# A change to a kernel

A Trainium2 kernel in raw Bass. Each change is traced through the code before it is run; then its result is given, and at the end why.

## The inputs

From the reference program:

~~~python
D_MODEL = 1024
BATCH = 1
SEQ = 256
DEPTH = 1
CTX_LEN = 256
GRID_W = 64
GDN_HEADS = 8
GDN_DK = 64
GDN_DV = 64
SSD_HEADS = 8
SSD_HEADDIM = 64
SSD_GROUPS = 2
SSD_STATE = 128
CONV_W = 5
CHUNK = 64
N_EXPERTS = 32
TOP_K = 4
D_EXPERT = 1024
SWIGLU_LIMIT = 7.0
SWIGLU_ALPHA = 1.702
MOE_BLOCK = 256
EPS = 1e-6
GDN_QK = GDN_HEADS * GDN_DK
GDN_V = GDN_HEADS * GDN_DV
GDN_CONV_CH = 2 * GDN_QK + GDN_V
GDN_COLS = GDN_CONV_CH + GDN_V + 4 * GDN_HEADS
SSD_INNER = SSD_HEADS * SSD_HEADDIM
SSD_BC = SSD_GROUPS * SSD_STATE
SSD_CONV_CH = SSD_INNER + 2 * SSD_BC
SSD_COLS = SSD_CONV_CH + SSD_INNER + 2 * SSD_HEADS
IN_COLS = GDN_COLS + SSD_COLS
D_MIX = GDN_V + SSD_INNER
kernel_name = "hybrid_gdn_ssd_moe_diffusion_layer"
~~~

The reference program's inputs, by name, type and shape:

~~~text
x: float32 [1, 256, 1024]
c: float32 [1, 1024]
ctx: float32 [1, 256, 1024]
c_ctx: float32 [1024]
w_ada: float32 [1, 1024, 6144]
b_ada: float32 [1, 6144]
norm_pre_mix: float32 [1, 1024]
norm_post_mix: float32 [1, 1024]
norm_pre_ffn: float32 [1, 1024]
norm_post_ffn: float32 [1, 1024]
w_in: float32 [1, 1024, 3632]
gdn_conv_w: float32 [1, 5, 1536]
gdn_A_log: float32 [1, 2, 8]
gdn_dt_bias: float32 [1, 2, 8]
gdn_norm_w: float32 [1, 64]
ssd_conv_w: float32 [1, 5, 1024]
ssd_conv_b: float32 [1, 1024]
ssd_A_log: float32 [1, 2, 8]
ssd_dt_bias: float32 [1, 2, 8]
ssd_D: float32 [1, 8]
ssd_norm_w: float32 [1, 512]
w_out: float32 [1, 1024, 1024]
w_router: float32 [1, 1024, 32]
b_router: float32 [1, 32]
w_gate: float32 [1, 32, 1024, 1024]
b_gate: float32 [1, 32, 1024]
w_up: float32 [1, 32, 1024, 1024]
b_up: float32 [1, 32, 1024]
w_down: float32 [1, 32, 1024, 1024]
b_down: float32 [1, 32, 1024]
~~~

## The kernel

This version passes the check below. Parts that the changes do not touch are left out, as marked.

~~~python
from contextlib import ExitStack
import concourse.bass as bass
from concourse import mybir
F32 = mybir.dt.float32
BF16 = mybir.dt.bfloat16
I32 = mybir.dt.int32
ALU = mybir.AluOpType
ACT = mybir.ActivationFunctionType
AX = mybir.AxisListType
P = 128
D = 1024
KT = D // P
CTX = SEQ = 256
ROWS, GRID_W = 4, 64
H = 8
C = 64
NT = 4
# ... lines 18 to 26 left out
LEVELS = (2, 4, 8, 16, 32)
# ... lines 28 to 34 left out
FM = ([("k", i, True) for i in range(4)] + [("q", i, False) for i in range(4)]
      + [("v", i, True) for i in range(4)] + [("xs", i, True) for i in range(4)]
      + [("b", i, True) for i in range(2)] + [("c", i, False) for i in range(2)])
NFM = len(FM)
NKQ = 8
TURNED = []
for _i in range(NKQ, NFM):
    if FM[_i][0] in ("v", "xs", "b"):
        TURNED.append(_i)
    if NKQ + 2 <= _i < NKQ + 6:
# ... lines 45 to 50 stand in the diff
    for name, n in (("ident", 128), ("pick", 2), ("eps", 1), ("lnq", 1), ("zero", 1),
                    ("tri", 256), ("neg", 256), ("same", 128), ("row", 256),
                    ("qmask", 5 * 256), ("rowb", 128),
                    ("before", 128), ("ones", 128), ("slots", 128), ("iota32", 32),
                    ("eye96", 32)):
        CONSTS[name] = (at, n)
# ... lines 57 to 59 left out
NFIRST = CONSTS["tri"][0]
# ... lines 61 to 65 left out
class Lane:
# ... lines 67 to 72 left out
    def mark(self, *step):
        self.n += 1
        if step:
            key = (self.name,) + step
            assert self.book.new.get(key, (self.sem_name,))[0] == self.sem_name, step
            self.book.new[key] = (self.sem_name, self.n)
        return self.sem, 1
    def own(self):
        return self.sem, self.n if self.turn is None else self.turn * self.per + self.n
    def at(self, who, *step, back=0, turn=None):
        name, value = self.book.old.get((who,) + step) or self.book.new.get((who,) + step) or (f"{who}_dry", 1)
        assert self.book.dry or (who,) + step in self.book.old, (who, step)
        if name in self.book.per_old:
            value = ((self.turn if turn is None else turn) - back) * self.book.per_old[name] + value
        return self.sems(name), value
# ... lines 88 to 94 left out
def view(ap, *dims):
    names = "abcdef"[:len(dims)]
    if len(dims) == 1:
        return ap
    return ap.rearrange(f"p ({' '.join(names)}) -> p {' '.join(names)}",
                        **{n: d for n, d in zip(names[:-1], dims[:-1])})
def lay_out_sbuf():
    at = {}
    def put(base, *items):
        for name, n in items:
            assert name not in at
            at[name] = (base, n)
            base += n
        assert base <= ARENA, (base, items)
        return base
# ... lines 110 to 113 left out
    g = put(ops, ("ada", 2 * 4096), ("modp", 4 * 512), ("modq", 512), ("nrm", 6 * 512), ("wsm", 384))
    late = ops + 14336
    assert g <= late
    put(late, ("xmT", KT * 768), ("win", 3 * 1024), ("pad", 2 * 520), ("conv", 2 * 512), ("xh", D), ("sc", 256))
    g = put(ops, ("MT", 2 * 2048), ("attnT", 2048), ("DT", 4 * 512))
    assert g == at["modp"][0]
    g = put(g, ("X0", 1024), ("XT0", 1024), ("Q", 1024), ("XTf", 2048), ("Xn", 512), ("Tn", 512))
    assert g == late
    put(g, ("kdS", 4096), ("US", 4096), ("WT", 2048), ("keG", 4 * 512))
    free = CONSTS["qmask"][0]
# ... lines 124 to 130 stand in the diff
    at["ahead1"] = (at["h"][0], 4096)
    e = put(e, ("ahead0", 4096), ("ring", PIECES * 4096))
    assert at["ahead2"][0] + 4096 == at["h"][0] and at["ahead1"][0] + 4096 == at["route"][0]
    put(at["ring"][0] + 3 * 4096, ("wout", KT * D), ("yt", 4 * 512), ("mixT", KT * 256))
    assert at["wout"][0] >= at["O"][0] + 1024 and at["yt"][0] >= at["kdS"][0] + 8192
    e = put(CONSTS["tri"][0], ("bst", D), ("b_part01", D), ("wr", 256))
    assert e <= CONSTS["before"][0]
    put(CONSTS["tri"][0], ("hid", 4 * 512))
    put(CONSTS["tri"][0], ("passed", BLOCKS * 32))
# ... lines 140 to 144 left out
AT = lay_out_sbuf()
def layer_program(nc, book, x, ctx, consts, cc, b_ada, w_ada, wfm, wz, wsm, cols, small, wrow, w_out, w_router,
                  w_gate, w_up, w_down, b_gate, b_up, b_down, out):
    stack = ExitStack()
    with stack:
        arena = stack.enter_context(nc.sbuf_tensor("arena", [P, ARENA], F32))
        intab = stack.enter_context(nc.sbuf_tensor("intab", [1, 112], I32))
        ps = [stack.enter_context(nc.psum_tensor(f"bank{i}", [P, 512], F32))[:, :] for i in range(8)]
# ... lines 153 to 157 left out
        def area(name, lo=0, n=None):
            base, size = AT[name]
            n = size - lo if n is None else n
            assert lo + n <= size, name
            return arena[:, base + lo:base + lo + n]
        def const(name, lo=0, n=None):
            base, size = CONSTS[name]
            return area("const", base + lo, size - lo if n is None else n)
        ident = const("ident")
# ... lines 167 to 169 left out
        eye64, eye32, group = area("eye64"), area("eye32"), area("group")
        qmask = view(const("qmask"), 5, 2, 128)
# ... lines 172 to 178 left out
        dskip, gnw = area("small", 64, 8), area("small", 72, 64)
# ... lines 180 to 186 left out
        zs = view(area("z"), 4, 512)
# ... lines 188 to 239 left out
        MT = view(area("MT"), 2, 32, C)
        X0, XT0, Q = (view(area(n), 2, 16, 32) for n in ("X0", "XT0", "Q"))
        XTf = view(area("XTf"), 32, C)
        Xn, Tn = (view(area(n), 16, 32) for n in ("Xn", "Tn"))
        keG = view(area("keG"), 4, H, C)
        WT = [view(area("WT", 1024 * t, 1024) if t < 2 else area("kT", 1024 * (t - 2), 1024), 4, 2, 128) for t in range(NT)]
        attnT = view(area("attnT"), 2, 2, H, C)
        Z8, Y8 = (view(area(n), 4, 8, 8) for n in ("Z8", "Y8"))
# ... lines 248 to 253 stand in the diff
        tric = view(area("tric"), 2, C)
        steps = ([view(area("attnT", 512 * G, 512), H, C) for G in range(4)] + [view(area("Q", 512 * G, 512), H, C) for G in range(2)]
# ... lines 256 to 262 stand in the diff
        SSt = view(area("Q"), 2, 512)
        mix = view(area("mix"), 2, D)
# ... lines 265 to 269 left out
        dskip_eye = area("XT0", 512, 512)
# ... lines 271 to 345 left out
        def _(sp):
# ... lines 347 to 390 left out
            for i in range(3, NFM):
# ... lines 392 to 396 left out
                    load_ada(use)
            L.stage("proj")
# ... lines 399 to 405 stand in the diff
            load("wout0", wout[:, 0:4], w_out_v[:, 0:4])
            for m, b in enumerate((b_gate, b_up, b_down)):
# ... lines 408 to 414 left out
            def piece(n, first, expert):
                m, c = order[n]
                place = (PIECES * first + n) % PLACES
                src = halves[m][bass.ds(expert, 1), c].rearrange("e p n -> p (e n)")
                sp.dma_start(places[place], src).then_inc(sems(f"in_place{place}"), 16)
# ... lines 420 to 472 left out
        def _(pe):
# ... lines 474 to 510 left out
            def z_of(m, t, half):
# ... lines 512 to 516 left out
                base = 256 + 256 * m + 128 * t
# ... lines 518 to 522 left out
            def small_products():
# ... lines 524 to 527 left out
                for part in range(2):
                    for k in range(KT):
                        g = k % 4
                        dst = view(ps[2 + part][32 * g:32 * g + 32, :], 2, 256)
# ... lines 532 to 580 left out
            def fm(i):
# ... lines 582 to 587 left out
                for k in range(KT):
# ... lines 589 to 592 left out
                    dst = ps[i % 2][:, 0:512 if both else 256]
                    if both:
                        dst = view(dst, 2, 256)
# ... lines 596 to 599 left out
            def norms():
                for i in range(NKQ):
# ... lines 602 to 605 left out
                    bk = ps[(2, 6, 4, 5)[i % 4]]
                    mm(bk[:, 0:w], const("same"), norm_of(i), start=True, stop=True).then_inc(*L.mark("ssq", i))
            def turn(i):
# ... lines 609 to 612 left out
                src = kT[:, j] if kind == "k" else bT[:, j] if kind == "b" else conv[:, i % 2]
# ... lines 614 to 624 left out
            def gram(t):
                if t == 3:
                    pe.wait_ge(*L.at("dve", "rel", 5))
                first = gram_bank[t]
# ... lines 629 to 678 left out
            L.stage("delta")
            def unit(b, u):
                return b[:, 128 * u:128 * u + 128]
# ... lines 682 to 702 stand in the diff
                pe.wait_ge(*L.at("dve", "Q", b))
                for u in range(16):
                    for d in range(2):
                        for hh in range(2):
                            r = quarter(2 * hh + d)
                            last = mm(ps[4 + b][r, 32 * u:32 * u + 32], XT0[r, d, u, :], Q[r, d, u, :], start=True, stop=True)
                last.then_inc(*L.mark("XQ", b))
                if b == 0:
                    pe.wait_ge(*L.at("dve", "MT", 5))
                for d in range(2):
                    for u in range(16):
                        for i in range(4):
                            r = quarter(i)
                            last = mm(ps[6 + d][r, 32 * u:32 * u + 32], Q[r, d, u, :], XT0[r, d, u, :], start=True, stop=True)
                last.then_inc(*L.mark("QX", b))
            def last_product(b):
                pe.wait_ge(*L.at("act", "Xn", b))
                for u in range(16):
                    for d in range(2):
                        other = slice(32 - 32 * d, 64 - 32 * d)
                        for hh in range(2):
                            from_, to = quarter(2 * hh + d), quarter(2 * hh + 1 - d)
                            last = mm(ps[4 + b][to, 32 * u:32 * u + 32], MT[from_, b, 16 * d + u, other], Xn[from_, u, :],
                                      start=True, stop=True)
                last.then_inc(*L.mark("T", b))
# ... lines 728 to 735 stand in the diff
                        for hh in range(2):
                            from_, to = quarter(2 * hh + 1 - d), quarter(2 * hh + d)
# ... lines 738 to 752 stand in the diff
                            for par in range(2):
                                for half in range(2):
                                    r = slice(64 * half, 64 * half + 64)
                                    last = mm(ps[half][64 * par:64 * par + 64, 256 * d + 64 * hp:256 * d + 64 * hp + 64],
                                              keG[r, 2 * (t % 2) + d, 2 * hp + par, :], XTf[r, 16 * d + 8 * (t % 2) + 2 * hp + par, :],
# ... lines 758 to 765 stand in the diff
                                last = mm(ps[2 + d][r, 64 * head:64 * head + 64], XTf[r, 16 * d + 8 * (t % 2) + head, :],
                                          v_tm[r, t, 64 * head:64 * head + 64], start=True, stop=True)
# ... lines 768 to 777 stand in the diff
                    for half in range(2):
                        r = slice(64 * half, 64 * half + 64)
                        last = mm(bk[r, 64 * head:64 * head + 64], gA[r, 2 + t, ch:ch + 1].broadcast_to([64, 64]),
# ... lines 781 to 786 stand in the diff
                            r = slice(64 * half, 64 * half + 64)
                            tokens = slice(128 * t + 64 * half, 128 * t + 64 * half + 64)
                            last = mm(ps[7][r, 64 * (2 * t + g):64 * (2 * t + g) + 64],
                                      bT[:, g, 256 + 128 * t + 64 * half:320 + 128 * t + 64 * half], cT[:, g, tokens], start=True, stop=True)
                last.then_inc(*L.mark("cb"))
            def ssd_input(n, d):
                t, half = divmod(step_of(n, d), 2)
# ... lines 794 to 801 left out
            pe.wait_ge(*L.at("act", "pad", NFM - 1))
# ... lines 803 to 805 left out
            level_p(0)
# ... lines 807 to 809 left out
            gram(3)
            pe.wait_ge(*L.at("dve", "rel", 7))
# ... lines 812 to 827 stand in the diff
            pe.wait_ge(*L.at("dve", "srel", 1))
            for n in range(8):
                if n:
                    pe.wait_ge(*L.at("dve", "S", n))
                    for head in range(H):
                        hp, par = divmod(head, 2)
                        r = slice(64 * par, 64 * par + 64)
                        for d in range(2):
                            t, half = divmod(step_of(n, d), 2)
# ... lines 837 to 852 left out
                pe.wait_ge(*L.at("pool", "kdS", 1 if n < 4 else 3))
# ... lines 854 to 1085 left out
        def _(act):
            L = lane("act")
            f = nc.scalar.activation
            def xt_out(t, ks, step):
# ... lines 1090 to 1092 left out
                base = {2: 256, 3: 384, 0: 0, 1: 128}[t]
                for k in ks:
                    src = ps[xt_bank[t][k // 4]][:, (k % 4) * 128:(k % 4) * 128 + 128]
# ... lines 1096 to 1153 left out
            def silu_of(i):
# ... lines 1155 to 1157 left out
                dst = {"k": kT, "q": qT, "b": bT, "c": cT}[kind][:, j] if kind in "kqbc" else conv[:, i % 2, 0:w]
                f(dst, conv[:, i % 2, 0:w], ACT.Silu).then_inc(*L.mark("silu", i))
            def turned_of(i):
# ... lines 1161 to 1163 left out
                dst = {"k": k_tm, "v": v_tm, "xs": xs_tm, "b": b_tm}[kind][:, :, 128 * j:128 * j + 128]
                f(dst, view(ps[4 + n % 2][:, :], 4, 128), ACT.Copy).then_inc(*L.mark("turned", i))
            for i in range(NFM + 1):
                if i < NFM:
# ... lines 1168 to 1171 left out
                    f(pad[:, i % 2, 0:w, 2:258], view(ps[i % 2][:, 0:256 * w], w, 256) if both
                      else ps[i % 2][:, 0:256].rearrange("p (a b) -> p a b", a=1), ACT.Copy).then_inc(*L.mark("pad", i))
                    if i <= NKQ + 1:
                        silu_of(i)
                if i == NKQ + 1:
                    for m in range(NKQ):
                        act.wait_ge(*L.at("pe", "ssq", m))
                        bk = ps[(2, 6, 4, 5)[m % 4]]
                        f(norm_of(m), bk[:, 0:512 if FM[m][2] else 256], ACT.Ln, bias=const("eps")).then_inc(*L.mark("ln", m))
# ... lines 1181 to 1193 left out
                if ADA_AT <= i < ADA_AT + 8:
# ... lines 1195 to 1198 left out
                    f(modq, ps[3][:, :], ACT.Copy).then_inc(*L.mark("mod", use))
                if NKQ + 1 < i < NFM:
# ... lines 1201 to 1205 left out
            act.nop().then_inc(*L.mark("end", "proj"))
            barrier(act, L, "proj")
# ... lines 1208 to 1228 stand in the diff
                    for half in range(2):
                        f(WT[t][:, :, :, 64 * half:64 * half + 64].rearrange("p h d c -> p d h c"), view(ps[half][:, :], 2, 4, C),
                          ACT.Copy, scale=-1.0).then_inc(*L.mark("WT", t))
                    if b == 0:
                        for d in range(2):
                            act.wait_ge(*L.at("pe", "U", 2 * t + d))
                            for half in range(2):
                                r = slice(64 * half, 64 * half + 64)
                                f(US[r, step_of(2 * t + half, d)], ps[2 + d][r, :], ACT.Copy).then_inc(*L.mark("U", 2 * t + d))
            def ssd_decay(G):
                act.wait_ge(*L.at("dve", "srel", G))
                f(sM[:, G], sM[:, G], ACT.Exp).then_inc(*L.mark("sDT", G))
            def ssd_steps(G):
                t, d = divmod(G, 2)
                act.wait_ge(*L.at("dve", "smt", G))
                for head in range(H):
                    f(sM[:, G, head], sM[:, G, head], ACT.Copy,
                      scale=sp_[:, 2 + t, 16 + 8 * d + head:17 + 8 * d + head]).then_inc(*L.mark("sM", G))
            def ssd_weigh(t, d):
                act.wait_ge(*L.at("pool", "wss"))
                act.wait_ge(*L.at("pe", "W", 3))
                for head in range(H):
                    f(xw[1][:, t - 2, d, head, :], xs_tm[:, t, 64 * head:64 * head + 64], ACT.Copy,
                      scale=wss[:, t, 8 * d + head:8 * d + head + 1]).then_inc(*L.mark("xw", t, d))
# ... lines 1253 to 1261 stand in the diff
            ssd_weigh(2, 0)
            for d in range(2):
                act.wait_ge(*L.at("pe", "BX", 0, d))
                f(SSt[:, d], ps[2 + d][:, :], ACT.Copy).then_inc(*L.mark("SS", 1, d))
            ssd_decay(2)
            ssd_weigh(3, 1)
            ssd_decay(3)
# ... lines 1269 to 1274 left out
            for t in range(2):
                act.wait_ge(*L.at("dve", "Oss", t))
                f(ssq[:, 8 * t:8 * t + 8], ngrp[:, t, 0:8], ACT.Sqrt, scale=1.0 / C, bias=const("eps")).then_inc(*L.mark("Or", t))
            act.wait_ge(*L.own())
            L.stage("ssd")
            def mixed_out(m, t):
                act.wait_ge(*L.at("pe", "mixT", m, t))
                src = view(ps[1][:, :], 4, 128)
                if m == 0:
                    f(mixT[:, 0:4, 128 * t:128 * t + 128], src, ACT.Copy).then_inc(*L.mark("mixT", m, t))
                else:
                    for k in range(4):
                        dst = mixT[:, 4 + k, :].rearrange("p (r w) -> p w r", r=ROWS)[:, 32 * t:32 * t + 32, :]
                        f(dst, src[:, k].rearrange("p (w r) -> p w r", r=ROWS), ACT.Copy).then_inc(*L.mark("mixT", m, t))
            def y_root(t):
                act.wait_ge(*L.at("dve", "Yss", t))
                f(newt[:, t, 13:15], ngrp[:, t, 0:2], ACT.Sqrt, scale=1.0 / 256, bias=const("eps")).then_inc(*L.mark("Yr", t))
            mixed_out(0, 0)
            act.wait_ge(*L.at("pe", "rcols"))
            f(rcols, view(ps[4][:, 0:32], 2, KT, 2)[:, :, :, 0], ACT.Copy).then_inc(*L.mark("rcols"))
# ... lines 1295 to 1383 left out
        def _(dve):
# ... lines 1385 to 1448 left out
            def xt_out(t, ks, step):
                dve.wait_ge(*L.at("pe", "xT", t))
                j, base = (0, 128 * t) if t >= 2 else (1, 128 * t)
                for k in ks:
                    src = ps[xt_bank[t][k // 4]][:, (k % 4) * 128:(k % 4) * 128 + 128]
                    v.tensor_scalar(xmT[:, k, base:base + 128], src, a1[:, k, j:j + 1], modc[:, k, j:j + 1], ALU.mult, ALU.add).then_inc(*L.mark(step, t))
            def modulation(half):
# ... lines 1456 to 1458 left out
                dst = modc.rearrange("p (s k) j -> p s k j", s=2)[:, :, four]
                src = view(ps[2 + half][:, 0:32], 2, 8, 2)[:, :, four]
# ... lines 1461 to 1510 left out
            def conv_of(i):
# ... lines 1512 to 1517 left out
                dst = conv[:, i % 2, 0:n].rearrange("p (a b) -> p a b", a=w)
                for tap in range(5):
                    src = pad[:, i % 2, 0:w, tap:tap + 256]
# ... lines 1521 to 1546 left out
            def couple(G):
# ... lines 1548 to 1551 left out
                for par in range(2):
                    bk, DT_ = ps[gram_bank[t] + par], DTs[G][:, par:8:2]
                    if t >= 2:
                        v.tensor_tensor(attnT[:, t - 2, d, par:8:2], view(bk[:, 256:512], 4, C), DT_, ALU.mult).then_inc(*L.mark())
                    u = 16 * d + 8 * t_in
                    src = bk[:, 256:512] if t == 1 else bk[:, 0:256]
                    v.tensor_tensor(MT[:, b, u + par:u + 8:2], view(src, 4, C), DT_, ALU.mult).then_inc(*L.mark("MT", G))
            def pack_blocks(b):
                dve.wait_ge(*L.own())
                packed = view(area("tmp", 512, 512), 32, 16)
# ... lines 1562 to 1568 stand in the diff
                dve.wait_ge(*L.own())
                v.transpose(view(area("tmp", 0, 512), 16, 32), packed.rearrange("p u c -> p c u")).then_inc(*L.mark())
            def solve_rows(b):
# ... lines 1572 to 1586 left out
                for i in range(2, 8):
                    t_ = view(area("tmp", 0, 4 * i * i), 4, i, i)
                    dve.wait_ge(*L.own())
                    v.tensor_tensor(t_, Y8[:, :, 0:i, 0:i].rearrange("p b j k -> p b k j"),
                                    Z8[:, :, i, 0:i].unsqueeze(2).broadcast_to([P, 4, i, i]), ALU.mult).then_inc(*L.mark())
                    dve.wait_ge(*L.own())
                    v.tensor_reduce(Y8[:, :, i, 0:i], t_, AX.X, ALU.add).then_inc(*L.mark())
            def solve_corner(b):
                t_ = view(area("tmp"), 2, 8, 8, 8)
                dve.wait_ge(*L.own())
                for j in range(2):
                    v.tensor_tensor(t_[:, j], Y8[:, 2 * j].rearrange("p j k -> p k j").unsqueeze(2).broadcast_to([P, 8, 8, 8]),
                                    Z21[:, j].unsqueeze(1).broadcast_to([P, 8, 8, 8]), ALU.mult).then_inc(*L.mark())
                dve.wait_ge(*L.own())
                v.tensor_reduce(T1.rearrange("p a b c -> p (a b c)"), view(area("tmp"), 128, 8), AX.X, ALU.add).then_inc(*L.mark())
                dve.wait_ge(*L.own())
                for j in range(2):
                    v.tensor_tensor(t_[:, j], Y8[:, 2 * j + 1].unsqueeze(2).broadcast_to([P, 8, 8, 8]),
                                    T1[:, j].unsqueeze(1).broadcast_to([P, 8, 8, 8]), ALU.mult).then_inc(*L.mark())
            def solve_whole(b):
                t_ = view(area("tmp"), 2, 8, 8, 8)
                dve.wait_ge(*L.own())
                for j in range(2):
# ... lines 1610 to 1612 left out
                    v.tensor_reduce(Ysym[:, j, 8:16, 0:8], t_[:, j], AX.X, ALU.add).then_inc(*L.mark())
                dve.wait_ge(*L.own())
                for j in range(2):
                    v.tensor_copy(Ysym[:, j, 0:8, 8:16], Ysym[:, j, 8:16, 0:8].rearrange("p r k -> p k r")).then_inc(*L.mark("Ysym", b))
            def spread_inverses(b):
                src = view(area("tmp", 0, 512), 32, 16)
# ... lines 1619 to 1627 stand in the diff
                        v.tensor_tensor(dst[:, d].rearrange("p u (b c) -> p u b c", b=2),
                                        src[:, 16 * d:16 * d + 16, :].unsqueeze(2).broadcast_to([P, 16, 2, 16]),
                                        m_.rearrange("p (b c) -> p b c", b=2).unsqueeze(1).broadcast_to([P, 16, 2, 16]),
                                        ALU.mult).then_inc(*L.mark(step, b))
# ... lines 1632 to 1643 stand in the diff
                if ADA_AT < i <= ADA_AT + 8:
                    row_out(i - ADA_AT + 3)
                if i == 2:
                    dve.wait_ge(*L.at("pe", "cum"))
                    for d in range(2):
                        for t in range(NT):
# ... lines 1650 to 1654 left out
                    dve.wait_ge(*L.at("act", "lnb"))
                    v.tensor_tensor(Gs, Gc[:, :, 0:16], lnb, ALU.add).then_inc(*L.mark("Gs"))
                if i == NKQ + 2:
# ... lines 1658 to 1664 stand in the diff
                if i == SOLVE_AT + 1:
                    decay(2)
                    decay(3)
# ... lines 1668 to 1684 left out
            def quarter(i):
                return slice(32 * i, 32 * i + 32)
            for G in range(4, 8):
                decay(G)
            level(0)
            for G in range(4, 8):
                couple(G)
            pack_blocks(1)
            solve_rows(1)
# ... lines 1694 to 1705 stand in the diff
                cb = view(ps[7][:, 128 * (G // 2):128 * (G // 2) + 128], 2, C).unsqueeze(2).broadcast_to([P, 2, 4, C])
                s_ = sM[:, G].rearrange("p (g h) c -> p g h c", g=2)
                v.tensor_tensor(s_, s_, cb, ALU.mult).then_inc(*L.mark("smt", G))
            def ssd_state(n, d):
                dve.wait_ge(*L.at("pe", "BX", n, d))
# ... lines 1711 to 1720 stand in the diff
                ssd_couple(G)
            for n in range(4):
                t, d = divmod(n, 2)
                dve.wait_ge(*L.at("pe", "U", 4 + n))
                for half in range(2):
                    r = slice(64 * half, 64 * half + 64)
                    v.tensor_copy(US[r, step_of(4 + 2 * t + half, d)], ps[2 + n % 2][r, :]).then_inc(*L.mark("U", 4 + n))
            for n in range(8):
                if n:
                    dve.wait_ge(*L.at("pe", "WS", n))
                    if n < 4:
                        dve.wait_ge(*L.at("act", "U", 3))
# ... lines 1733 to 1747 left out
                        v.tensor_copy(nxt[:, 256 * d:256 * d + 256], ps[4 + d][:, 0:256]).then_inc(*L.mark("S", 1))
# ... lines 1749 to 1752 left out
                        v.tensor_tensor(nxt[:, c_], Se[:, n % 2, c_], ps[4 + d][:, 0:256], ALU.add).then_inc(*L.mark("S", n + 1))
# ... lines 1754 to 1762 left out
            def read_out(t):
# ... lines 1764 to 1766 left out
                for d in range(2):
                    for par in range(2):
                        e_ = eG[:, 2 + t, 8 * d + par:8 * d + 8:2].unsqueeze(2).broadcast_to([P, 4, C])
                        dst = (o_ if d == 0 else tmp).rearrange("p (a b c) -> p a b c", a=4, b=2)[:, :, par, :]
# ... lines 1771 to 1939 left out
            v.tensor_copy(intab[0:1, 111:112], extra[0:1, 0:1]).then_inc(*L.mark("first"))
# ... lines 1941 to 2050 left out
        def _(pool):
            L = lane("pool")
            g_ = nc.gpsimd
            L.stage("proj")
            for half, step in enumerate(("xmTA", "xmT")):
                pool.wait_ge(*L.at("act", step, 2))
                pool.wait_ge(*L.at("dve", step, 3))
                for r in range(ROWS):
                    four = slice(4 * half, 4 * half + 4)
                    dst = xmT[:, four, 512:768].rearrange("p k (w r) -> p k w r", r=ROWS)[:, :, :, r]
# ... lines 2061 to 2068 left out
                g_.tensor_copy(eye64[r], ident[r, 64 * half:64 * half + 64]).then_inc(*L.mark("eye64"))
# ... lines 2070 to 2072 left out
            g_.tensor_tensor(eye32, eye64[:, 0:32], eye64[:, 32:64], ALU.add).then_inc(*L.mark("eye32"))
# ... lines 2074 to 2087 left out
            g_.tensor_scalar(own[:, 2], own[:, 2], 1.5, None, ALU.mult).then_inc(*L.mark())
            for d in range(2):
                pool.wait_ge(*L.own())
                g_.tensor_tensor(mX[:, d], own[:, 1 - d], mQ[:, d], ALU.add).then_inc(*L.mark())
                pool.wait_ge(*L.own())
                g_.tensor_tensor(mX[:, d], mX[:, d], own[:, 2], ALU.subtract).then_inc(*L.mark("masks"))
            for i in range(NKQ):
                kind, j, both = FM[i]
                src = {"k": kT, "q": qT}[kind][:, j]
                pool.wait_ge(*L.at("act", "silu", i))
                pool.wait_ge(*L.own())
                g_.tensor_tensor(norm_of(i), src, src, ALU.mult).then_inc(*L.mark("sq", i))
            def start_decay(G):
# ... lines 2101 to 2103 left out
                g_.tensor_tensor(DTs[G], reach[:, d].unsqueeze(1).broadcast_to([P, H, C]),
                                 Gs[:, t, 8 * d:8 * d + 8].unsqueeze(2).broadcast_to([P, H, C]), ALU.subtract).then_inc(*L.mark("NG", G))
            def steps_of(G):
                t, d = divmod(G, 2)
                pool.wait_ge(*L.own())
                g_.tensor_tensor(steps[G], tric[:, d].unsqueeze(1).broadcast_to([P, H, C]),
                                 gA[:, t, 8 * d:8 * d + 8].unsqueeze(2).broadcast_to([P, H, C]), ALU.mult).then_inc(*L.mark("steps", G))
# ... lines 2111 to 2115 left out
            for i in range(NKQ):
                kind, j, both = FM[i]
                dst = {"k": kT, "q": qT}[kind][:, j]
                pool.wait_ge(*L.at("act", "rn", i))
                pool.wait_ge(*L.own())
                g_.tensor_tensor(dst, dst, norm_of(i), ALU.mult).then_inc(*L.mark("kT", i))
            pool.wait_ge(*L.at("dve", "row", 11))
            pool.wait_ge(*L.own())
# ... lines 2124 to 2129 stand in the diff
            pool.wait_ge(*L.at("dve", "eglb"))
            for par in range(2):
                r = slice(64 * par, 64 * par + 64)
                for c_ in range(8):
                    for d in range(2):
                        pool.wait_ge(*L.own())
                        g_.tensor_copy(eglS[r, step_of(c_, d), d], eglb[r, c_ % 2, c_ // 2, 8 * d + par:8 * d + 8:2]).then_inc(*L.mark("eglS"))
# ... lines 2137 to 2144 left out
            def keg(G):
                t, d = divmod(G, 2)
                if G >= 4:
                    pool.wait_ge(*L.at("pe", "W", G // 2 - 2))
# ... lines 2149 to 2162 stand in the diff
                    g_.tensor_tensor(view(kdS[:, 2 * t + d], H, C), view(k_tm[:, t], H, C),
                                     ekdb[:, t, 8 * d:8 * d + 8].unsqueeze(2).broadcast_to([P, H, C]), ALU.mult).then_inc(*L.mark("kdS", t))
# ... lines 2165 to 2177 stand in the diff
                pool.wait_ge(*L.own())
                g_.tensor_tensor(sM[:, G], negc[:, d].unsqueeze(1).broadcast_to([P, H, C]),
# ... lines 2180 to 2194 stand in the diff
                g_.tensor_tensor(view(dskip_eye, H, C)[r], ident[r, 64 * half:64 * half + 64].unsqueeze(1).broadcast_to([64, H, C]),
                                 dskip[r].unsqueeze(2).broadcast_to([64, H, C]), ALU.mult).then_inc(*L.mark())
            def skip(t):
                pool.wait_ge(*L.at("act", "sM", 2 * t))
                pool.wait_ge(*L.own())
                s_ = sM[:, 2 * t].rearrange("p h c -> p (h c)")
                g_.tensor_tensor(s_, s_, dskip_eye, ALU.add).then_inc(*L.mark("skip", t))
            def ssd_fade(n, d):
# ... lines 2203 to 2206 left out
                g_.tensor_tensor(view(state_of(n + 1)[:, d], H, C), view(state_of(n)[:, d], H, C), e_, ALU.mult).then_inc(*L.mark("SSe", n, d))
            fades = {1: ((1, 0), (1, 1)), 2: ((2, 0),), 3: ((2, 1),), 4: ((3, 0),), 5: ((3, 1), (4, 0)),
                     6: ((4, 1), (5, 0), (5, 1), (6, 0), (6, 1))}
            for n in range(1, 7):
# ... lines 2211 to 2214 left out
                g_.tensor_tensor(view(Se[:, n % 2], 8, C), view(cur, 8, C), e_, ALU.mult).then_inc(*L.mark("Se", n))
# ... lines 2216 to 2224 left out
            g_.tensor_tensor(wrs, wr, rcols[:, 0].unsqueeze(2).broadcast_to([P, KT, 32]), ALU.mult).then_inc(*L.mark("wrs"))
# ... lines 2226 to 2228 left out
            g_.tensor_tensor(b_all, b_all, b_rt, ALU.add).then_inc(*L.mark("b_all"))
# ... lines 2230 to 2277 left out
def constants(np):
# ... lines 2279 to 2287 left out
    def level(n, d, c, s):
        if d:
            c, s = s, c
        block = (c // (2 * n) == s // (2 * n)) & (c % (2 * n) >= n) & (s % (2 * n) < n)
        return (c == s) * 1.0 - block
# ... lines 2293 to 2307 left out
~~~

## The check

Each version is built for the chip and then run in the instruction-level simulator with its race detector on. The run must end, and the outputs must be finite and agree with the reference within bounds. A version can fail by a data race, a semaphore race, a deadlock, NaN or inf, wrong values, a read of memory that it has not written, or a refusal by the build. The simulator fills memory that was never written with NaN and refuses most reads of bytes that still belong to an earlier tile.

## Change 1, to the kernel above

~~~diff
--- before.py
+++ after.py
@@ -45,6 +45,7 @@
         TURNED.append(_i - NKQ - 2)
 ADA_AT = 1
 SOLVE_AT = 11
+GROUP_ORDER = (0, 2, 1, 3)
 CONSTS = {}
 def _const_layout():
     at = 0
@@ -124,7 +125,12 @@
     free = put(free, ("Z21", 128), ("T1", 128), ("own", 96), ("mX", 64), ("mQ", 64), ("tric", 128), ("eye64", 64), ("eye32", 32), ("group", 4))
     assert free <= CONSTS["qmask"][0] + 256 * LEVELS.index(16)
     put(CONSTS["qmask"][0] + 256 * LEVELS.index(32), ("negc", 128), ("negs", 128))
+    put(CONSTS["qmask"][0] + 256 * LEVELS.index(16), ("blocks", 128), ("edge", 32), ("off", 4))
     put(at["x"][0], ("tmp", 1024), ("Ysym", 512), ("Z8", 256), ("Y8", 256))
+    put(at["X0"][0], ("inv_t", 2048))
+    put(at["US"][0] + 2048, ("inv", 2048))
+    put(at["kdS"][0] + 2048, ("down", 2048))
+    assert at["XT0"][0] == at["X0"][0] + 1024
     put(at["Xn"][0], ("O", 1024))
     e = put(keep, ("mix", 2 * D), ("h", 2 * D), ("hT", KT * 256), ("route", 1500), ("bias", 3 * 512), ("hp", 3 * D))
     at["ahead2"] = (at["rows"][0] + 2 * D, 4096)
@@ -248,6 +254,8 @@
         Z21, T1 = (view(area(n), 2, 8, 8) for n in ("Z21", "T1"))
         Ysym = view(area("Ysym"), 2, 16, 16)
         mX, mQ = (view(area(n), 2, 32) for n in ("mX", "mQ"))
+        blocks, edge, off = view(area("blocks"), 2, 4, 16), view(area("edge"), 2, 16), area("off")
+        inv_t, inv, down = (view(area(n), 32, C) for n in ("inv_t", "inv", "down"))
         kdS, US = view(area("kdS"), 8, 512), view(area("US"), 8, 512)
         S, Sx, Se = view(area("MT", 0, 2048), 4, 512), area("XT0", 0, 512), view(area("X0"), 2, 512)
         sM = DT
@@ -256,7 +264,6 @@
                  + [view(area(n), H, C) for n in ("Xn", "Tn")])
         g_bank = (6, 7, 6, 7, 0, 1, 4, 5)
         gram_bank = (2, 2, 6, 0)
-        p_bank = (2, 6)
         DTs = [DT[:, G] for G in range(4)] + [view(area("XTf", 512 * G, 512), H, C) for G in range(4)]
         xw = [view(area("MT", 2048, 2048), 2, 2, H, C), view(area("keG"), 2, 2, H, C)]
         SS = [view(area(n, lo, 1024), 2, 512) for n, lo in (("XTf", 0), ("XTf", 1024), ("k_tm", 0), ("k_tm", 1024))]
@@ -399,7 +406,7 @@
             sp.wait_ge(*L.own())
             sp.nop().then_inc(*L.mark("end", "proj"))
             barrier(sp, L, "proj")
-            sp.wait_ge(*L.at("dve", "XT0", 1))
+            sp.wait_ge(*L.at("dve", "inv", GROUP_ORDER[3]))
             load("x", xin, x.rearrange("(t p) d -> p t d", p=P))
             w_out_v = w_out.rearrange("(k p) n -> p k n", p=P)
             sp.wait_ge(*L.at("pe", "KV", 6))
@@ -682,21 +689,17 @@
             def quarter(i):
                 return slice(32 * i, 32 * i + 32)
             def level_p(b):
-                if b == 0:
-                    pe.wait_ge(*L.at("dve", "MT", 3))
-                    pe.wait_ge(*L.at("pool", "eye32"))
-                    for d in range(2):
-                        mm(ps[2 + d], ident, eye32.unsqueeze(1).broadcast_to([P, 16, 32]), start=True, stop=False)
-                else:
-                    pe.wait_ge(*L.at("pool", "unit", 7))
-                    pe.wait_ge(*L.at("act", "XTd", 0))
+                pe.wait_ge(*L.at("dve", "MT", 3))
+                pe.wait_ge(*L.at("pool", "eye32"))
+                for d in range(2):
+                    mm(ps[2 + d], ident, eye32.unsqueeze(1).broadcast_to([P, 16, 32]), start=True, stop=False)
                 pe.wait_ge(*L.at("dve", "X0", b))
                 for d in range(2):
                     for u in range(16):
                         for i in range(4):
                             r = quarter(i)
-                            last = mm(ps[p_bank[b] + d][r, 32 * u:32 * u + 32], MT[r, b, 16 * d + u, 32 * (i % 2):32 * (i % 2) + 32],
-                                      X0[r, d, u, :], start=b == 1, stop=b == 1 or u == 15)
+                            last = mm(ps[2 + d][r, 32 * u:32 * u + 32], MT[r, b, 16 * d + u, 32 * (i % 2):32 * (i % 2) + 32],
+                                      X0[r, d, u, :], start=False, stop=u == 15)
                 last.then_inc(*L.mark("P", b))
             def level_x(b):
                 pe.wait_ge(*L.at("dve", "XT0", b))
@@ -728,8 +731,6 @@
             def last_level(b):
                 pe.wait_ge(*L.at("act", "Tn", b))
                 pe.wait_ge(*L.at("act", "XTd", b))
-                if b:
-                    pe.wait_ge(*L.at("dve", "XTd", b))
                 for u in range(16):
                     for d in range(2):
                         other = slice(32 - 32 * d, 64 - 32 * d)
@@ -738,15 +739,31 @@
                             last = mm(ps[4 + b][to, 32 * u:32 * u + 32], Tn[from_, u, :], XTf[from_, 16 * d + u, other],
                                       start=True, stop=True)
                 last.then_inc(*L.mark("XTo", b))
+            def downward(n, g):
+                if n == 0:
+                    pe.wait_ge(*L.at("dve", "inv_t", g))
+                    pe.wait_ge(*(L.at("act", "WT", 1) if GROUP_ORDER.index(g) < 2 else L.at("act", "U", 3)))
+                elif n == 1:
+                    pe.wait_ge(*L.at("dve", "inv", g))
+                    pe.wait_ge(*L.at("dve", "down", g))
+                else:
+                    pe.wait_ge(*L.at("dve", "whole", n - 1, g))
+                for u in range(8 * g, 8 * g + 8):
+                    for half in range(2):
+                        r = slice(64 * half, 64 * half + 64)
+                        last = mm(ps[GROUP_ORDER.index(g)][r, 64 * (u % 8):64 * (u % 8) + 64], (down[r, u, :] if n else MT[r, 1, u, :]),
+                                  (inv_t, inv, XTf, XTf)[n][r, u, :], start=True, stop=True)
+                last.then_inc(*L.mark("down", n, g))
             def solved(b):
-                pe.wait_ge(*L.at("act", "XTo", b))
-                if b:
-                    pe.wait_ge(*L.at("dve", "XTo", 1))
-                else:
+                if b == 0:
+                    pe.wait_ge(*L.at("act", "XTo", b))
                     pe.wait_ge(*L.at("dve", "MT", 7))
                 for t in range(2 * b, 2 * b + 2):
                     pe.wait_ge(*L.at("pool", "keG", 2 * t + 1))
-                    if t:
+                    if b:
+                        for g in GROUP_ORDER[:2] if t == 2 else GROUP_ORDER[2:]:
+                            pe.wait_ge(*L.at("dve", "whole", 3, g))
+                    if t in (1, 3):
                         pe.wait_ge(*L.at("act", "WT", t - 1))
                     for d in range(2):
                         for hp in range(4):
@@ -758,8 +775,10 @@
                                               start=True, stop=True)
                     last.then_inc(*L.mark("W", t))
                     for d in range(2):
-                        if t:
-                            pe.wait_ge(*L.at("act" if t <= 2 else "dve", "U", 2 * t - 2 + d))
+                        if t in (1, 3):
+                            pe.wait_ge(*L.at("act" if t == 1 else "dve", "U", 2 * t - 2 + d))
+                        elif t == 2:
+                            pe.wait_ge(*L.at("dve", "whole", 3, GROUP_ORDER[2 + d]))
                         for head in range(H):
                             for half in range(2):
                                 r = slice(64 * half, 64 * half + 64)
@@ -768,10 +787,8 @@
                         last.then_inc(*L.mark("U", 2 * t + d))
             def ssd_decay(G):
                 t, d = divmod(G, 2)
-                bk = ps[(6, 4, 6, 6)[G]]
-                if G == 1:
-                    pe.wait_ge(*L.at("act", "XTo", 0))
-                elif G:
+                bk = ps[(6, 5, 6, 6)[G]]
+                if G > 1:
                     pe.wait_ge(*L.at("dve", "srel", (0, 2)[G - 2]))
                 for head in range(H):
                     ch = 16 + 8 * d + head
@@ -781,6 +798,7 @@
                                   tri[r, d, 64 * half:64 * half + 64], start=True, stop=True)
                 last.then_inc(*L.mark("sG", G))
             def ssd_gram():
+                pe.wait_ge(*L.at("act", "silu", NFM - 1))
                 for t in range(2):
                     for g in range(2):
                         for half in range(2):
@@ -812,16 +830,13 @@
             level_x(0)
             last_product(0)
             last_level(0)
+            ssd_gram()
+            ssd_decay(0)
             solved(0)
-            level_p(1)
-            level_x(1)
-            last_product(1)
-            last_level(1)
-            pe.wait_ge(*L.at("act", "XTd", 1))
-            pe.wait_ge(*L.at("dve", "XTd", 1))
-            ssd_decay(0)
+            for n in range(4):
+                for g in GROUP_ORDER:
+                    downward(n, g)
             ssd_decay(1)
-            ssd_gram()
             solved(1)
             pe.wait_ge(*L.at("act", "WT", 3))
             pe.wait_ge(*L.at("dve", "U", 7))
@@ -1208,21 +1223,21 @@
             L.stage("delta")
             def quarter(i):
                 return slice(32 * i, 32 * i + 32)
-            def inverses(b):
-                act.wait_ge(*L.at("pe", "XQ", b))
-                f(Xn, view(ps[4 + b][:, :], 16, 32), ACT.Copy).then_inc(*L.mark("Xn", b))
-                act.wait_ge(*L.at("pe", "QX", b))
+            def inverses():
+                act.wait_ge(*L.at("pe", "XQ", 0))
+                f(Xn, view(ps[4][:, :], 16, 32), ACT.Copy).then_inc(*L.mark("Xn", 0))
+                act.wait_ge(*L.at("pe", "QX", 0))
                 act.wait_ge(*L.at("pool", "XTf"))
-                for d in range(1 if b else 2):
+                for d in range(2):
                     for i in range(4):
                         r = quarter(i)
-                        f(XTf[r, 16 * d:16 * d + 16, 32 * (i % 2):32 * (i % 2) + 32], view(ps[6 + d][r, :], 16, 32), ACT.Copy).then_inc(*L.mark("XTd", b))
-                act.wait_ge(*L.at("pe", "T", b))
-                f(Tn, view(ps[4 + b][:, :], 16, 32), ACT.Copy, scale=-1.0).then_inc(*L.mark("Tn", b))
-                act.wait_ge(*L.at("pe", "XTo", b))
-                for hh, d in ((0, 0), (0, 1), (1, 0), (1, 1)) if b == 0 else ((0, 0), (0, 1)):
+                        f(XTf[r, 16 * d:16 * d + 16, 32 * (i % 2):32 * (i % 2) + 32], view(ps[6 + d][r, :], 16, 32), ACT.Copy).then_inc(*L.mark("XTd", 0))
+                act.wait_ge(*L.at("pe", "T", 0))
+                f(Tn, view(ps[4][:, :], 16, 32), ACT.Copy, scale=-1.0).then_inc(*L.mark("Tn", 0))
+                act.wait_ge(*L.at("pe", "XTo", 0))
+                for hh, d in ((0, 0), (0, 1), (1, 0), (1, 1)):
                     r = quarter(2 * hh + d)
-                    f(XTf[r, 16 * d:16 * d + 16, 32 - 32 * d:64 - 32 * d], view(ps[4 + b][r, :], 16, 32), ACT.Copy).then_inc(*L.mark("XTo", b))
+                    f(XTf[r, 16 * d:16 * d + 16, 32 - 32 * d:64 - 32 * d], view(ps[4][r, :], 16, 32), ACT.Copy).then_inc(*L.mark("XTo", 0))
             def solutions(b):
                 for t in range(2 * b, 2 * b + 2):
                     act.wait_ge(*L.at("pe", "W", t))
@@ -1253,9 +1268,8 @@
             f(ssq[:, 0:1], const("eps"), ACT.Exp).then_inc(*L.mark())
             for G in range(4, 8):
                 decays(G)
-            inverses(0)
+            inverses()
             solutions(0)
-            inverses(1)
             ssd_decay(0)
             ssd_decay(1)
             solutions(1)
@@ -1562,7 +1576,7 @@
                 for g in range(4):
                     src, of = MT[:, b, :, 16 * g:16 * g + 16], group[:, g:g + 1]
                     if g == 0:
-                        v.tensor_scalar(packed, src, of, None, ALU.mult).then_inc(*L.mark())
+                        v.tensor_scalar(packed, src, of, None, ALU.mult).then_inc(*L.mark("first", b))
                     else:
                         dve.wait_ge(*L.own())
                         v.scalar_tensor_tensor(out=packed, in0=src, scalar=of, in1=packed, op0=ALU.mult, op1=ALU.add).then_inc(*L.mark("packed", b))
@@ -1619,9 +1633,17 @@
                 dve.wait_ge(*L.own())
                 v.transpose(src.rearrange("p u c -> p c u"), area("Ysym").rearrange("p (u c) -> p c u", c=16)).then_inc(*L.mark("turned", b))
                 dve.wait_ge(*L.at("pool", "masks"))
+                dve.wait_ge(*L.own())
                 if b:
-                    dve.wait_ge(*L.at("pe", "QX", b - 1))
-                dve.wait_ge(*L.own())
+                    dve.wait_ge(*L.at("pe", "QX", 0))
+                    dve.wait_ge(*L.at("pool", "blocks"))
+                    for dst, step in ((inv_t, "inv_t"), (inv, "inv")):
+                        for g in GROUP_ORDER:
+                            m_ = blocks[:, g // 2 if step == "inv_t" else 1 - g // 2]
+                            v.tensor_tensor(dst[:, 8 * g:8 * g + 8].rearrange("p u (b c) -> p u b c", b=4),
+                                            src[:, 8 * g:8 * g + 8, :].unsqueeze(2).broadcast_to([P, 8, 4, 16]),
+                                            m_.unsqueeze(1).broadcast_to([P, 8, 4, 16]), ALU.mult).then_inc(*L.mark(step, g))
+                    return
                 for dst, step in ((X0, "X0"), (XT0, "XT0")):
                     for d in range(2):
                         m_ = mX[:, d if step == "X0" else 1 - d]
@@ -1632,12 +1654,15 @@
             def level(b):
                 dve.wait_ge(*L.at("pe", "P", b))
                 for d in range(2):
-                    v.tensor_tensor(Q[:, d], view(ps[p_bank[b] + d][:, :], 16, 32), mQ[:, d].unsqueeze(1).broadcast_to([P, 16, 32]), ALU.mult).then_inc(*L.mark("Q", b))
-            def inverses(b):
-                dve.wait_ge(*L.at("pe", "QX", b))
-                for i in range(4):
-                    r = quarter(i)
-                    v.tensor_copy(XTf[r, 16:32, 32 * (i % 2):32 * (i % 2) + 32], view(ps[7][r, :], 16, 32)).then_inc(*L.mark("XTd", b))
+                    v.tensor_tensor(Q[:, d], view(ps[2 + d][:, :], 16, 32), mQ[:, d].unsqueeze(1).broadcast_to([P, 16, 32]), ALU.mult).then_inc(*L.mark("Q", b))
+            def downward(n, g):
+                us = slice(8 * g, 8 * g + 8)
+                dve.wait_ge(*L.at("pe", "down", n, g))
+                if n == 0:
+                    v.tensor_tensor(down[:, us].rearrange("p u (b c) -> p u b c", b=4), view(ps[GROUP_ORDER.index(g)][:, :], 8, 4, 16),
+                                    off.unsqueeze(1).unsqueeze(3).broadcast_to([P, 8, 4, 16]), ALU.mult).then_inc(*L.mark("down", g))
+                else:
+                    v.tensor_tensor(XTf[:, us], view(ps[GROUP_ORDER.index(g)][:, :], 8, C), inv[:, us], ALU.add).then_inc(*L.mark("whole", n, g))
             for i in range(NFM + 1):
                 if i < NFM:
                     conv_of(i)
@@ -1658,7 +1683,7 @@
                     dve.wait_ge(*L.at("pe", "eglb"))
                     v.tensor_copy(eglb.rearrange("p a b c -> p (a b c)"), ps[6][:, 256:512]).then_inc(*L.mark("eglb"))
                     dve.wait_ge(*L.at("pool", "eye64"))
-                    v.tensor_reduce(group, eye64.rearrange("p (g c) -> p g c", g=4), AX.X, ALU.add).then_inc(*L.mark())
+                    v.tensor_reduce(group, eye64.rearrange("p (g c) -> p g c", g=4), AX.X, ALU.add).then_inc(*L.mark("group"))
                 if i == SOLVE_AT:
                     decay(0)
                     decay(1)
@@ -1694,12 +1719,14 @@
             solve_corner(1)
             solve_whole(1)
             spread_inverses(1)
-            level(1)
-            inverses(1)
+            dve.wait_ge(*L.own())
+            for n in range(4):
+                for g in GROUP_ORDER:
+                    downward(n, g)
             def ssd_rel(G):
                 dve.wait_ge(*L.at("pe", "sG", G))
                 dve.wait_ge(*L.at("pool", "sNG", G))
-                v.tensor_tensor(sM[:, G], view(ps[(6, 4, 6, 6)[G]][:, :], H, C), sM[:, G], ALU.add).then_inc(*L.mark("srel", G))
+                v.tensor_tensor(sM[:, G], view(ps[(6, 5, 6, 6)[G]][:, :], H, C), sM[:, G], ALU.add).then_inc(*L.mark("srel", G))
             def ssd_couple(G):
                 dve.wait_ge(*L.at("act", "sDT", G))
                 dve.wait_ge(*L.at("pe", "cb"))
@@ -1711,10 +1738,6 @@
                 dve.wait_ge(*L.at("pool", "SSe", n, d))
                 dst = state_of(n + 1)[:, d]
                 v.tensor_tensor(dst, dst, ps[2 + d][:, :], ALU.add).then_inc(*L.mark("SS", n + 1, d))
-            dve.wait_ge(*L.at("pe", "XTo", 1))
-            for hh, d in ((1, 0), (1, 1)):
-                r = quarter(2 * hh + d)
-                v.tensor_copy(XTf[r, 16 * d:16 * d + 16, 32 - 32 * d:64 - 32 * d], view(ps[5][r, :], 16, 32)).then_inc(*L.mark("XTo", 1))
             for G in range(2):
                 ssd_rel(G)
             for G in range(2):
@@ -2124,6 +2147,13 @@
             g_.memset(area("Y8"), 0.0).then_inc(*L.mark())
             pool.wait_ge(*L.own())
             g_.memset(view(area("Y8"), 4, 64)[:, :, 0:64:9], 1.0).then_inc(*L.mark("Y8"))
+            pool.wait_ge(*L.at("dve", "group"))
+            g_.tensor_tensor(edge, mX[:, :, 0:16], mX[:, :, 16:32], ALU.add).then_inc(*L.mark())
+            g_.tensor_scalar(off, group, -1.0, None, ALU.add).then_inc(*L.mark())
+            for d in range(2):
+                pool.wait_ge(*L.own())
+                g_.tensor_tensor(blocks[:, d], edge[:, d].unsqueeze(1).broadcast_to([P, 4, 16]),
+                                 group.unsqueeze(2).broadcast_to([P, 4, 16]), ALU.mult).then_inc(*L.mark("blocks"))
             pool.wait_ge(*L.at("act", "ekd"))
             pool.wait_ge(*L.own())
             g_.tensor_tensor(ekdb, ekd[:, :, 0:16], beta, ALU.mult).then_inc(*L.mark())
@@ -2149,14 +2179,6 @@
                 pool.wait_ge(*L.own())
                 g_.tensor_tensor(keG[:, G % 4], view(k_tm[:, t], H, C),
                                  eG[:, t, 8 * d:8 * d + 8].unsqueeze(2).broadcast_to([P, H, C]), ALU.mult).then_inc(*L.mark("keG", G))
-            def unit_diagonal(G):
-                t, d = divmod(G, 2)
-                u = MT[:, t // 2, 16 * d + 8 * (t % 2):16 * d + 8 * (t % 2) + 8]
-                pool.wait_ge(*L.at("dve", "packed", G // 4))
-                for half in range(2):
-                    pool.wait_ge(*L.own())
-                    g_.affine_select(out=u, in_=u, compare_op=ALU.not_equal, fill=1.0, base=-64 * half,
-                                     pattern=[[0, H], [-1, C]], channel_multiplier=1).then_inc(*L.mark("unit", G))
             def last_decays(t):
                 for d in range(2):
                     pool.wait_ge(*L.own())
@@ -2165,13 +2187,13 @@
             for G in range(4):
                 keg(G)
             pool.wait_ge(*L.at("dve", "MT", 7))
+            pool.wait_ge(*L.at("dve", "first", 1))
             pool.wait_ge(*L.own())
             g_.memset(area("XTf"), 0.0).then_inc(*L.mark("XTf"))
-            pool.wait_ge(*L.at("dve", "XT0", 1))
+            for t in range(2):
+                last_decays(t)
             for G in range(4, 8):
-                unit_diagonal(G)
-            for t in range(NT):
-                last_decays(t)
+                keg(G)
             for G in range(4):
                 t, d = divmod(G, 2)
                 pool.wait_ge(*L.at("dve", "MT", 4 + G))
@@ -2180,15 +2202,16 @@
                                  Gc[:, 2 + t, 16 + 8 * d:24 + 8 * d].unsqueeze(2).broadcast_to([P, H, C]), ALU.subtract).then_inc(*L.mark("sNG", G))
             pool.wait_ge(*L.own())
             g_.tensor_tensor(wss, ekd[:, :, 16:32], sp_[:, :, 16:32], ALU.mult).then_inc(*L.mark("wss"))
-            for t in range(2):
-                g_.tensor_tensor(view(zs[:, t], H, C), view(zs[:, t], H, C), gnw.unsqueeze(1).broadcast_to([P, H, C]), ALU.mult).then_inc(*L.mark("zg", t))
-            for G in range(4, 8):
-                keg(G)
-            pool.wait_ge(*L.at("pe", "T", 1))
+            pool.wait_ge(*L.at("pe", "down", 0, GROUP_ORDER[3]))
             for t, d in ((0, 0), (1, 1), (1, 0), (0, 1)):
                 pool.wait_ge(*L.own())
                 g_.tensor_tensor(xw[0][:, t, d], view(xs_tm[:, t], H, C),
                                  wss[:, t, 8 * d:8 * d + 8].unsqueeze(2).broadcast_to([P, H, C]), ALU.mult).then_inc(*L.mark("xw", t, d))
+            pool.wait_ge(*L.at("pe", "down", 3, GROUP_ORDER[3]))
+            for t in range(2, NT):
+                last_decays(t)
+            for t in range(2):
+                g_.tensor_tensor(view(zs[:, t], H, C), view(zs[:, t], H, C), gnw.unsqueeze(1).broadcast_to([P, H, C]), ALU.mult).then_inc(*L.mark("zg", t))
             for half in range(2):
                 r = slice(64 * half, 64 * half + 64)
                 pool.wait_ge(*L.own())
~~~

### Trace

1. Hunks in order.
- `GROUP_ORDER = (0, 2, 1, 3)` is added.
- Layout: `blocks`, `edge`, `off` at the qmask slice of level 16; `inv_t` over X0 and XT0; `inv` at US+2048; `down` at kdS+2048.
- Views for these are added and `p_bank` goes.
- SP: the `x` load waits for `inv` of group 3 instead of `XT0` 1.
- PE: `level_p` is only for b=0; `downward(n, g)` is added in banks 0..3; `solved` gets new waits; `ssd_decay(1)` moves from bank 4 to bank 5; `ssd_gram` and `ssd_decay(0)` move ahead of `solved(0)`.
- ACT: `inverses()` only for b=0.
- DVE: `spread_inverses(1)` writes `inv_t` and `inv`; `downward` replaces level, inverses and XTo.
- Pool: `blocks` are built, `unit_diagonal` goes, `keg(4..7)` and `last_decays` move.

2. Algebra. With M unit triangular in 64-blocks and D its 16-blocks, `inv_t` and `inv` are block-diagonal spreads of the 16x16 inverses. n=0 computes `MT[r,1,u,:]`ᵀ times `inv_t`, masked by `off`. n=1 computes downᵀ·inv, then adds inv; n=2 and n=3 compute downᵀ·XTf + inv. With N = down this yields inv + N'inv + N'²inv + N'³inv. N is nilpotent of order 4 over four 16-blocks, so three additions complete the series. Is the sign right? `off = group - 1`, which is 0 on the own block and -1 elsewhere, so the sign and the removal of diagonal blocks come together. The broadcast of `off` [P,4] over u and c masks columns by the row's own group. This closes the mask, and explains why the unit diagonal is no longer needed: diagonal blocks of M do not survive. Row group of output p against column block b holds, since `inv_t` is block diagonal and column block b of the product is M'[·,b]·inv_t[b].

3. Operand masks. `edge = mX[:, :, 0:16] + mX[:, :, 16:32]`. The line `g_.tensor_tensor(mX[:, d], own[:, 1 - d], mQ[:, d], ALU.add)` less `own[:, 2]` leaves mX values whose construction is partly left out. Old code spread `src` by `mX[d]` into 32-wide blocks, each row having one live 16-block; the sum of the two halves is that row's coefficient whichever half it sits in. X0 uses mX[d] and XT0 uses mX[1-d]; new `inv_t` uses `blocks[g//2]`, and `inv` uses 1-g//2. Groups 0,1 are u 0..15 (d=0), groups 2,3 are d=1, so the direction index agrees. Shape: edge [P,2,16], `edge[:, d].unsqueeze(1)` gives [P,4,16], group gives [P,4,16]. These agree. `off` and `edge` are on the same Pool queue and `blocks` has an own wait before each read of edge; `mX` was written earlier on Pool. The first new op, on `mX`, stands after several `pool.wait_ge(*L.own())` lines, the nearest before the Y8 second memset, so mX has completed.

4. Space of `blocks`: qmask slice of level index 3, at 768, n 164 words, below the next slice at 1024 where `negc` starts. But free must end by 768, which the assert keeps. Is the slice still read when Pool writes it? The qmask constant is used in building `mQ`, in lines partly left out: `LEVELS` 16 would be a mask read by Pool. mQ is plausibly that of level 32 or 16. Pool reads precede Pool writes with an own wait between. DVE's use of qmask is not printed.

5. `dve "group"`: now marked, and Pool waits on it before reading. DVE writes it at i == NKQ+2 = 10; Pool's wait comes after `Y8`. Does Pool block anything DVE needs before i=10? Y8 comes before. `eglS` copies already wait for `eglb`, marked just above `group`. The new wait adds one instruction, which itself waits only for `eye64`, early in Pool. No cycle.

6. `inv_t` over X0 and XT0. Before `spread_inverses(1)`, PE reads X0 in P 0 and XT0 in XQ/QX 0; DVE waits `QX` 0, the last reader. `src` in tmp is protected by the own wait. `inv` at US+2048 is the upper half: US is indexed [8,512], so 2048 words are steps 4..7. U writes: `step_of(2*t+half, d)` for t 0,1, halves 0..3: in d=0 presumably steps 0..3, in d=1 steps 7..4 or an order involving the context tokens. The printed line `pe.wait_ge(*L.at("pool", "kdS", 1 if n < 4 else 3))` shows the first four steps use t 0,1 in both directions, so b=0 fills steps 0..3 (words 0..2047). `inv` occupies steps 4..7. The first to write those is DVE, in `U` 4..7, after its own reads of `inv`; this closes.

7. `down` at kdS+2048 is kdS rows 4..7, i.e. 2*t+d for t=2,3. Pool now calls `last_decays` for t 0,1 early, touching rows 0..3, and for t 2,3 only after `pe "down", 3, GROUP_ORDER[3]`. PE matmuls complete in order by the Trainium skill's TensorE page, so that wait covers every read of `down`. DVE's write of `down` comes earlier still, through the PE waits. Closed.

8. Banks in `downward`: g=0→0, 2→1, 1→2, 3→3.
- First trip n=0, g=0: waits `inv_t` 0 and `act WT 1`; bank 0 was last read by ACT for W 1, so it is free. g=2 uses bank 1 likewise.
- g=1,3: banks 2,3, wait `act U 3`, their last reader.
- Middle n=1, g=1: bank 2 is rewritten after `dve down 1`, which read it; `inv` 1 is written.
- Last n=3, g=3: waits `whole 2 3`.

XTf group g is written by DVE only after `down n g`, its reader, completes.

9. First XTf write, n=1: were solved(0)'s reads of XTf complete? `down 1 g` is marked behind W 1 and U 3 on PE. ACT's XTd and XTo writes were waited for by PE earlier. Pool's memset precedes XTd. Closed. All 64 columns are written, so no stale zeros matter.

10. `solved(1)`. t=2 reads XTf u 0..7 and 16..23, groups 0 and 2, which `GROUP_ORDER[:2]` covers, and those are also banks 0,1. U for d=0,1 writes banks 2,3, freed by `whole 3` of groups 1 and 3 = `GROUP_ORDER[2+d]`. t=3 waits groups 1,3, then `act WT 2` and `dve U 4+d`. keG 5 and 7 are awaited. For t=0 the branch waits nothing extra: banks 0,1 hold gram(3), read by `couple`, covered by `MT` 7; banks 2,3 were read by `level(0)`, covered by the PE wait on `Q` 0.

11. Banks 5, 6, 7. `ssd_gram` writes bank 7 and `ssd_decay(0)` bank 6 right after `last_level(0)`, which waited `act XTd 0`, the last reader of both. `ssd_decay(1)` in bank 5: last reader is decay of G=7 (`g_bank` 5), awaited by `dve rel 7`. Bank 4 has an unfinished XTo read, but 5 is another bank. Later state products in 4+d follow the wait on `srel` 1. `ssd_rel` reads the same tuple (6, 5, 6, 6).

12. Reuse. `xw[0]` is MT words 2048..4095, MT[:,1]; Pool waits `down 0` of group 3, its last PE reader, and DVE's packing lies behind `inv_t`. `dskip_eye` and Se overlie `inv_t`; Pool comes there after `down 3`. The `x` load overlies tmp; `inv` of group 3 is the last printed tmp read in the solve.

13. Deadlock. Pool keg(4..7) waits W 0 and W 1, which need keG 1, 3 and the XTf memset, all earlier on Pool. sNG follows; DVE needs it only after `downward`, which needs nothing more of Pool. ACT: solutions(0), then `srel` 0,1, then W 2. PE `ssd_decay(1)` stands before solved(1), so `srel` 1 can arrive. DVE's U 4 follows `ssd_couple`, needing sDT, issued before solutions(1). No cycle.

14. Names: ("dve","first",1) differs from ("dve","first"); no printed wait on the removed b=1 marks remains. The wait for `first` 1 only delays the memset.

15. Weighing. No printed access is unordered and the series is exact for four blocks. The riskiest new access is `inv` and `down` inside US and kdS, closed by the step split and by Pool's wait on `down 3`. Residual doubt lies in unseen mask lines and other uses of the qmask slice. The forecast is a pass.

Verdict before the run: it passes the check (chance of passing: 80 in 100).

### Result

The version passed the check. It also gave the right result on a Trainium2 chip.

## Why change 1 passed

A near version failed with a data race:

~~~text
PsumBankConflict: PSUM bank conflict (core 0): PE WRITE(bank1) and the earlier DVE READ(bank1) both use PSUM bank 1, partitions 0-31, and nothing orders them: the earlier instruction is DVE instruction #330 and engine PE is only synchronized with DVE instructions through #329.
Prior Instruction I-5305 : DVE TensorTensor wait:S[pe_delta]>=34 out=[dt.float32@arena_set+37769:[[53093, 128], [1, 512]]] in=[dt.float32@bank1_set:[[512, 128], [1, 512]], dt.float32@arena_set+46985:[[53093, 128], [1, 512]]] op=AluOpType.add  update:S[dve_delta]++1
[cut]
~~~

From that version to this one (the hunks that bear on the fault; 2 others are left out):

~~~diff
--- before.py
+++ after.py
@@ -752,5 +752,5 @@
                     for half in range(2):
                         r = slice(64 * half, 64 * half + 64)
-                        last = mm(ps[g][r, 64 * (u % 8):64 * (u % 8) + 64], (down[r, u, :] if n else MT[r, 1, u, :]),
+                        last = mm(ps[GROUP_ORDER.index(g)][r, 64 * (u % 8):64 * (u % 8) + 64], (down[r, u, :] if n else MT[r, 1, u, :]),
                                   (inv_t, inv, XTf, XTf)[n][r, u, :], start=True, stop=True)
                 last.then_inc(*L.mark("down", n, g))
@@ -762,6 +762,6 @@
                     pe.wait_ge(*L.at("pool", "keG", 2 * t + 1))
                     if b:
-                        for g in (0, 1) if t == 2 else (2, 3):
-                            pe.wait_ge(*L.at("dve", "whole", 3, GROUP_ORDER[g]))
+                        for g in GROUP_ORDER[:2] if t == 2 else GROUP_ORDER[2:]:
+                            pe.wait_ge(*L.at("dve", "whole", 3, g))
                     if t in (1, 3):
                         pe.wait_ge(*L.at("act", "WT", t - 1))
@@ -778,4 +778,6 @@
                         if t in (1, 3):
                             pe.wait_ge(*L.at("act" if t == 1 else "dve", "U", 2 * t - 2 + d))
+                        elif t == 2:
+                            pe.wait_ge(*L.at("dve", "whole", 3, GROUP_ORDER[2 + d]))
                         for head in range(H):
                             for half in range(2):
@@ -1658,8 +1660,8 @@
                 dve.wait_ge(*L.at("pe", "down", n, g))
                 if n == 0:
-                    v.tensor_tensor(down[:, us].rearrange("p u (b c) -> p u b c", b=4), view(ps[g][:, :], 8, 4, 16),
+                    v.tensor_tensor(down[:, us].rearrange("p u (b c) -> p u b c", b=4), view(ps[GROUP_ORDER.index(g)][:, :], 8, 4, 16),
                                     off.unsqueeze(1).unsqueeze(3).broadcast_to([P, 8, 4, 16]), ALU.mult).then_inc(*L.mark("down", g))
                 else:
-                    v.tensor_tensor(XTf[:, us], view(ps[g][:, :], 8, C), inv[:, us], ALU.add).then_inc(*L.mark("whole", n, g))
+                    v.tensor_tensor(XTf[:, us], view(ps[GROUP_ORDER.index(g)][:, :], 8, C), inv[:, us], ALU.add).then_inc(*L.mark("whole", n, g))
             for i in range(NFM + 1):
                 if i < NFM:
~~~

The easiest place to break is the hand-back of banks 0 to 3 from the block solve to `solved(1)`. Groups run in the order 0, 2, 1, 3. W of t=2 writes banks 0 and 1 (`ps[half]`) after waiting for `whole 3` of the first two groups in that order, 0 and 2. This is enough because `ps[GROUP_ORDER.index(g)]`, on PE and in both DVE reads, puts group 0 in bank 0 and group 2 in bank 1.

The near version used `ps[g]`. Its waits, `(0, 1)` mapped through `GROUP_ORDER`, named the same groups 0 and 2, but bank 1 then belonged to group 1, the third to finish. That fits the message: PE is ordered through DVE #329, and #330, an add reading bank 1, is unordered. The PE instruction is cut off; it is likely W of t=2.

By the near version's code, though its message does not report this: U of t=2, d=1 into bank 3 also had no wait for group 3. The new `elif t == 2` line waits for groups 1 and 3, now in banks 2 and 3.

The rule is in the message, and the Trainium skill's PSUM page agrees: two engines on one bank and quadrant need an ordering between them.

The trace in hindsight. Steps 8 and 10 decided it: they matched bank to group position and found that `GROUP_ORDER[:2]` covers banks 0 and 1 and `GROUP_ORDER[2+d]` covers banks 2 and 3. That is the ordering the near version lacked.

Step 11 is false in "Bank 4 has an unfinished XTo read": `ssd_decay(1)` comes after `solved(0)`, which already waited for `act XTo 0`, so that read had finished. Bank 5 is safe by the `dve rel 7` wait in any case.

Step 4 (other uses of the qmask slice), step 3 (mX values) and step 6 ("presumably" for `step_of`) rested on left-out lines. The pass, with the right result on the chip, settles these doubts for this program.

To carry over. When work is reordered across PSUM banks, list for each later write the bank, the group that last used it and the group its wait names. Where no other wait or barrier orders the write after the bank's last use, bank index and wait must follow the same order, unless the wait names a group that the same engine finishes later.
